# A change to a kernel

A Trainium2 kernel in Tile for eight cores. Each change is traced through the code before it is run; then its result is given, and at the end why.

## The inputs

From the reference program:

~~~python
D_MODEL = 1024
BATCH = 1
SEQ = 256
DEPTH = 2
GRID_W = 64
N_MEM = 256
HEAD_DIM = 64
N_MIX_HEADS = D_MODEL // HEAD_DIM
ML_HEADS = (3 * N_MIX_HEADS) // 8
NA_HEADS = (N_MIX_HEADS - ML_HEADS) // 2
GLA_HEADS = N_MIX_HEADS - ML_HEADS - NA_HEADS
ML_DIM = ML_HEADS * HEAD_DIM
NA_DIM = NA_HEADS * HEAD_DIM
GLA_DK = HEAD_DIM // 2
GLA_KDIM = GLA_HEADS * GLA_DK
GLA_VDIM = GLA_HEADS * HEAD_DIM
D_MIX = ML_DIM + NA_DIM + GLA_VDIM
GLA_RANK = 16
GLA_TAU = 16.0
NA_KH_MAX = 8
NA_KW = 16
ML_CHUNK = 128
GLA_CHUNK = 64
X_HEADS = 4
X_HEAD_DIM = D_MODEL // X_HEADS
D_FF = ((8 * D_MODEL // 3 + 127) // 128) * 128
EPS = 1e-6
IN_SIZES = (ML_DIM, ML_DIM, ML_DIM, ML_DIM, 4 * ML_HEADS,
            NA_DIM, NA_DIM, NA_DIM,
            GLA_KDIM, GLA_KDIM, GLA_VDIM, GLA_VDIM, 2 * GLA_RANK)
IN_COLS = sum(IN_SIZES)
kernel_name = 'hybrid_mlstm_natten_gla_encoder'
~~~

The reference program's inputs, by name, type and shape, before any split over the cores:

~~~text
x: bfloat16 [1, 256, 1024]
mem: bfloat16 [1, 256, 1024]
mix_norm_g: bfloat16 [2, 1024]
w_in: bfloat16 [2, 1024, 3512]
ml_conv_w: bfloat16 [2, 3, 768]
ml_conv_b: bfloat16 [2, 768]
ml_gate_b: bfloat16 [2, 4, 6]
ml_norm_g: bfloat16 [2, 384]
na_rpb: bfloat16 [2, 5, 15, 31]
gla_a_w2: bfloat16 [2, 2, 16, 160]
gla_a_b: bfloat16 [2, 2, 160]
gla_norm_g: bfloat16 [2, 320]
w_out: bfloat16 [2, 1024, 1024]
xattn_norm_g: bfloat16 [2, 1024]
mem_norm_g: bfloat16 [2, 1024]
w_xq: bfloat16 [2, 1024, 1024]
w_xk: bfloat16 [2, 1024, 1024]
w_xv: bfloat16 [2, 1024, 1024]
w_xo: bfloat16 [2, 1024, 1024]
ffn_norm_g: bfloat16 [2, 1024]
w_up: bfloat16 [2, 1024, 5632]
ffn_conv_w: bfloat16 [2, 3, 2816]
ffn_conv_b: bfloat16 [2, 2816]
w_down: bfloat16 [2, 2816, 1024]
final_norm_g: bfloat16 [1024]
~~~

## The kernel

This version passes the check below. Parts that the changes do not touch are left out, as marked.

~~~python
import numpy as np
import ml_dtypes
import concourse.bass as bass
from concourse import mybir
ALU = mybir.AluOpType
ACT = mybir.ActivationFunctionType
AX = mybir.AxisListType
BF = mybir.dt.bfloat16
F32 = mybir.dt.float32
F16 = mybir.dt.float16
GROUPS = [list(range(8))]
ALL = ("core_a", "core_b", "hbm")
PAIR = ("core_a", "core_b")
EPS = 1e-6
NEG = -1e30
FT = [(0, 128), (128, 128), (256, 96)]
def input_shard_spec():
    return {
        "w_out": (None, None, ALL),
        "w_xq": (None, None, PAIR),
        "w_xk": (None, None, PAIR),
        "w_xv": (None, None, PAIR),
        "w_xo": (None, PAIR, None),
        "ffn_conv_w": (None, None, ALL),
        "ffn_conv_b": (None, ALL),
        "w_down": (None, ALL, None),
    }
# ... lines 28 to 46 left out
class Kernel:
    def __init__(self, tc, ins, outs, pool, ps):
        self.tc, self.nc, self.ins, self.out = tc, tc.nc, ins, outs[0]
        self.pool, self.psp = pool, ps
        self.gate = None
    def sb(self, shape, dt=BF, name=None, bufs=None, tag=None):
        kw = {} if bufs is None else {"bufs": bufs}
        return self.pool.tile(shape, dt, name=name, tag=tag or name, **kw)
    def big(self, shape, name):
        return self.pool.tile(shape, F16, name=name, tag="big", bufs=3)
    def ps(self, shape, dt=F32):
        return self.psp.tile(shape, dt, name="mm", tag="mm", bufs=6)
    def bg(self, shape, dt=F32):
        return self.psp.tile(shape, dt, name="bg", tag="bg", bufs=2)
    def load(self, out, in_):
        i = self.nc.sync.dma_start(out=out, in_=in_)
        if self.gate is not None:
            self.after(i, self.gate, mybir.DependencyClass.Sync)
    def setup(self):
        nc, ins = self.nc, self.ins
# ... lines 67 to 69 left out
        self.W = [dict(), dict()]
        W = self.W
# ... lines 72 to 94 left out
        bmr = self.sb([128, 2, 2, 4, 64], BF, "bmr")
        small = []
        def later(out, in_):
            small.append((out, in_))
# ... lines 99 to 139 left out
        self.ident = cb[:, 0:128]
# ... lines 141 to 143 left out
        self.mf = bass.AP(cb[:].tensor, cb[:, 512:640].offset, [list(cb[:].ap[0]), [0, 2], [1, 128]])
# ... lines 145 to 147 left out
        self.onesb = self.sb([128, 256], BF, "onesb")
# ... lines 149 to 168 left out
        self.onesm = self.sb([128, 1], BF, "onesm")
# ... lines 170 to 188 left out
    def consts(self):
        nc = self.nc
        cf = self.sb([128, 128], F32, "cf")
        nc.vector.tensor_copy(cf[:], self.ident)
        self.identf = cf[:]
        self.identh_t = self.sb([128, 128], F16, "identh")
        nc.gpsimd.tensor_copy(self.identh_t[:], self.ident)
        self.identh = self.identh_t[:]
    def params(self):
        nc, R, W = self.nc, self.raw, self.W
# ... lines 199 to 210 left out
        for l in range(2):
            W[l].update(nb=nb[:, 2 + l:3 + l], nbi=nb[:, l:l + 1], ng=ngf[:, l, :, :], w2=w2f[:, l, :, :], bmr=R["bmr"][:, l],
                        cw=[v1[:, 3 * l + t:3 * l + t + 1] for t in range(3)], cb=v1[:, 6 + l:7 + l])
    def params2(self, order, order2):
        nc, W = self.nc, self.W
        p = self.ps([128, 32], BF)
        self.after(nc.tensor.transpose(p[:], self.raw["rbt"][:], self.cb[0:32, 0:32]), order)
        vc = self.sb([128, 32], F32, "vc")
        self.i_vc = nc.vector.tensor_copy(vc[:], p[:])
        self.after(self.i_vc, order2)
        self.i_yt = order
        self.gown = [vc[:, i:i + 1] for i in (0, 2, 4, 1, 3, 5)]
        self.vc = vc
        for l in range(2):
            W[l]["fb"] = [vc[0:n, 14 + 8 * k + l:15 + 8 * k + l] for k, (o, n) in enumerate(FT)]
    def load_mixer(self, l):
        nc, ins, w = self.nc, self.ins, self.W[l]
# ... lines 228 to 233 left out
        tw = self.sb([128, 8, 320], BF, f"tw{l}")
# ... lines 235 to 257 left out
    def prep_mixer(self, l):
        nc, w = self.nc, self.W[l]
        bm = self.sb([128, 2, 256], BF, f"bm{l}")
        nm = self.nat
        nb = bass.AP(nm.tensor, nm.offset, [list(nm.ap[0]), [0, 8], [1, 64]])
        nc.gpsimd.tensor_tensor(out=bm[:].rearrange("p b (r c) -> p (b r) c", r=4), in0=w["bmr"].rearrange("p b r c -> p (b r) c"), in1=nb, op=ALU.add)
        w["bm"] = bm
    def load_mem(self, l, *names):
        for nm in names:
            t = self.sb([128, 8, 256], BF, f"{nm}{l}")
            self.load(t[:], self.ins[nm][l].rearrange("(k p) c -> p k c", p=128))
            self.W[l][nm] = t
            if self.small:
                self.load(*self.small.pop(0))
    def load_rest(self, l):
        nc, ins, w = self.nc, self.ins, self.W[l]
# ... lines 274 to 279 left out
        src = ins["w_out"][l]
# ... lines 281 to 292 left out
        dn = self.sb([128, 3, 1024], BF, f"dn{l}", tag="t_dn")
# ... lines 294 to 296 left out
    def prep_ffn(self, l):
        nc, w, vc = self.nc, self.W[l], self.vc
        fd = self.sb([128, 3, 3, 128], BF, f"fd{l}")
        idb = bass.AP(self.ident.tensor, self.ident.offset, [list(self.ident.ap[0]), [0, 3], [1, 128]])
        for k in range(3):
            c = vc[:, 8 + 8 * k + 3 * l:11 + 8 * k + 3 * l]
            cb = bass.AP(c.tensor, c.offset, [list(c.ap[0]), [1, 3], [0, 128]])
            i = nc.gpsimd.tensor_tensor(out=fd[:, k, :, :], in0=idb, in1=cb, op=ALU.mult)
            self.after(i, self.i_pow)
        w["fd"] = fd
    def rsqrt(self, ms, cols, name, eps=True):
        nc = self.nc
        if eps:
            m = self.sb([128, cols], F32, name + "m", bufs=2)
            nc.gpsimd.tensor_scalar(out=m[:], in0=ms, scalar1=EPS, scalar2=None, op0=ALU.add)
            ms = m[:]
        r = self.sb([128, cols], F32, name, bufs=2)
        self.i_pow = nc.gpsimd.tensor_tensor(out=r[:], in0=ms, in1=self.mhalf[:, 0:cols], op=ALU.pow)
        return r
# ... lines 316 to 326 left out
        ss = self.sb([128, 2], F32, "ss0")
# ... lines 328 to 331 left out
        hx = self.sb([128, 8, 256], F16, "hx", bufs=2)
        lo = self.sb([128, 8, 256], F16, "hxl")
# ... lines 334 to 347 left out
    def own(self):
        nc = self.nc
        h = self.sb([128, 256], F32, "hown", bufs=2)
        p = self.ps([128, 256], BF)
        for b in range(2):
            self.after(nc.tensor.transpose(p[:, b * 128:b * 128 + 128], self.x_own[:, b, :], self.ident), self.i_yt)
        self.after(nc.vector.tensor_copy(h[:], p[:]), self.i_vc)
        self.set_h(h)
    def warm(self, func, t):
        d = self.sb([1, 1], F32, "dummy", bufs=2)
        return self.nc.scalar.activation(d[:], t[0:1, 0:1], func)
    def after(self, a, b, kind=mybir.DependencyClass.NoSync):
        self.tc.add_manual_dep(a.ins if hasattr(a, "ins") else a, (b.ins if hasattr(b, "ins") else b).name, mybir.DependencyInfo(kind, mybir.DependencyReason.DATA), reason="order")
    def busy(self, rhs, n, order=None, p=None):
        p = p or self.bg([128, 256])
        for _ in range(n):
            i = self.nc.tensor.matmul(p[:, 0:rhs.shape[-1]], lhsT=self.onesb[:, 0:128], rhs=rhs, start=True, stop=True)
            if order is not None:
                self.after(i, order)
        return i
    def rbc(self, r, name="rb", ps=None):
        nc = self.nc
        d = self.sb([128, 2, 128], F32, "dg", bufs=2)
        i, c = self.identf, r[:]
        self.i_dg = nc.vector.tensor_tensor(out=d[:], in0=bass.AP(i.tensor, i.offset, [list(i.ap[0]), [0, 2], [1, 128]]), in1=bass.AP(c.tensor, c.offset, [list(c.ap[0]), [1, 2], [0, 128]]), op=ALU.mult)
        p = (ps or self.ps)([128, 256])
        self.i_rb = nc.tensor.matmul(p[:], lhsT=self.onesf, rhs=d[:].rearrange("p b f -> p (b f)"), start=True, stop=True)
        rb = self.sb([128, 256], F32, name, bufs=(2 if name == "rb" else 1))
        self.i_rbc = nc.scalar.copy(rb[:], p[:])
        return rb
    def set_h(self, h):
        nc = self.nc
        self.h = h
        self.g = self.gown[self.stage]
        self.stage += 1
        self.hg = self.sb([128, 256], F32, "hg", bufs=2)
        self.i_set = nc.vector.tensor_scalar(out=self.hg[:], in0=h[:], scalar1=self.g, scalar2=None, op0=ALU.mult)
    def gather_h(self, p, two=False, nxt=None, fill=None):
        nc, tc = self.nc, self.tc
        n = 2 if two else 1
        hb = self.sb([128, 256], F16, "hb", bufs=2)
        nc.vector.scalar_tensor_tensor(out=hb[:], in0=p[:], scalar=self.g, in1=self.hg[:], op0=ALU.mult, op1=ALU.add)
        hf = self.sb([128, 256], F32, "hown", bufs=2)
        nc.vector.tensor_tensor(out=hf[:], in0=p[:], in1=self.h[:], op=ALU.add)
        sq = self.sb([128, 256], F16, "sq", bufs=2)
        nc.scalar.activation(sq[:], hf[:], ACT.Square)
        if two:
            hl = self.sb([128, 256], F16, "hl")
            nc.vector.scalar_tensor_tensor(out=hl[:], in0=hf[:], scalar=self.g, in1=hb[:], op0=ALU.mult, op1=ALU.subtract)
        q = self.ps([128, 2])
        for b in range(2):
            i_q = nc.tensor.matmul(q[:, b:b + 1], lhsT=sq[:, b * 128:b * 128 + 128], rhs=self.onesm[:], start=True, stop=True)
        so = self.sb([128, 2], F32, "so", bufs=2)
        nc.vector.tensor_scalar(out=so[:], in0=q[:], scalar1=EPS / 8, scalar2=None, op0=ALU.add)
        if nxt is not None:
            self.warm(nxt, so)
        if fill is not None:
            self.mem_mm(fill[0], self.mark, fill[1])
        else:
            self.busy(hb[:], 14)
        hx = self.sb([128, 8, 256], F16, "hx", bufs=2)
        st = self.sb([128, 8, 2], F32, "st", bufs=2)
        dst, src = [hx, st], [hb, so]
        if two:
            lo = self.sb([128, 8, 256], F16, "hxl")
            dst.append(lo)
            src.append(hl)
        with tc.collective(replica_groups=GROUPS, shared_outs=[d[:] for d in dst], sems=len(dst)) as cc:
            inc = [cc.remote_dma_broadcast_einops(d[:], a[:], remote_sem=c, repeat="R p f -> S p R f") for d, a, c in zip(dst, src, cc.sems)]
            for d, c, i in zip(dst, cc.sems, inc):
                cc.wait_inc(c, i, acquire=[d[:]])
        self.set_h(hf)
        ss = self.sb([128, 2], F32, "ss", bufs=2)
        nc.vector.tensor_reduce(out=ss[:], in_=st[:].rearrange("p r b -> p b r"), axis=AX.X, op=ALU.add)
        r = self.rsqrt(ss[:], 2, "r", eps=False)
        return ((hx, lo) if two else (hx,)), r
    def alltoall(self, src, f, fill=None):
        if fill is None:
            self.busy(src[:, 7, :], 12)
        else:
            self.mem_mm(1, fill, "0")
        dst = self.big([128, 8, f], f"rcv{f}")
        with self.tc.collective(replica_groups=GROUPS, shared_outs=[dst[:]], sems=1) as cc:
            (r1,) = cc.sems
            i1 = cc.remote_dma_broadcast_einops(dst[:], src[:], remote_sem=r1, rearrange="R p S f -> S p R f")
            cc.wait_inc(r1, i1, acquire=[dst[:]])
        return dst
    def mixer(self, l, hx, r):
        nc, w, tc = self.nc, self.W[l], self.tc
        precise = l == 0
        DT = F32 if precise else F16
        identd = self.identf if precise else self.identh
        xp, vt, vn = self.xpad[0], self.v[l], self.vn
        nh = len(hx)
        def feat(wt, m, nh=nh, order=None):
            p = self.ps([128, 256])
            for k in range(8):
                for a in range(nh):
                    i = nc.tensor.matmul(p[0:m, :], lhsT=wt[:, k, :], rhs=hx[a][:, k, :], start=(k == 0 and a == 0), stop=(k == 7 and a == nh - 1))
                    if order is not None:
                        self.after(i, order)
                        order = None
                    self.mark = i
            return p
        p_q2 = feat(w["fq2"], 100, order=self.i_rb if l == 0 else None)
        if l == 1:
            self.gate = self.mark
            self.load_mem(1, "w_xv")
            self.load_rest(1)
            self.gate = None
        p_q1 = feat(w["fq1"], 128)
        rb = self.rb0 if l == 0 else self.rbc(r)
        i = nc.gpsimd.tensor_copy(w["fk2"][:, :, 32:64], w["fk2"][:, :, 0:32])
        if l == 0:
            i_k2 = i
        else:
            p_k2 = feat(w["fk2"], 64, order=self.i_rb)
        rr2 = self.sb([128, 4], F32, "rr2")
        nc.vector.tensor_tensor(out=rr2[:, 0:2], in0=r[:], in1=r[:], op=ALU.mult)
# ... lines 467 to 469 left out
        if l == 0:
            self.params()
            self.after(i_k2, self.i_w2)
        zi = self.ps([128, 2, 256])
        for i in range(2):
            if l == 1 and i == 0:
                i_k2 = self.mark
            i_zi = nc.tensor.matmul(zi[:, i, :], lhsT=w["w2"][64:100, i, :], rhs=ga[64:100, :], start=True, stop=True)
            if l == 1:
                self.after(i_zi, i_k2)
        sz = self.sb([128, 256], F32, "sz")
        i_sz = nc.scalar.activation(sz[0:97, :], zi[0:97, 0, :], ACT.Softplus, scale=-1.0, bias=w["nb"][0:97, :])
        P = self.sb([128, 256], F32, "P")
        nc.vector.tensor_tensor_scan(out=P[0:97, :], data0=self.onesf_t[0:97, :], data1=sz[0:97, :], initial=0.0, op0=ALU.mult, op1=ALU.add)
        R = slice(64, 97)
        cn = self.sb([128, 1], F32, "cn")
        nc.vector.scalar_tensor_tensor(out=cn[R, :], in0=P[R, 255:256], scalar=self.sgn[R, 1:2], in1=w["nbi"][R, :], op0=ALU.mult, op1=ALU.add)
        nc.vector.tensor_tensor(out=P[96:97, :], in0=P[96:97, :], in1=sz[96:97, :], op=ALU.subtract)
        A = self.sb([128, 256], F32, "A")
        nc.vector.scalar_tensor_tensor(out=A[R, :], in0=P[R, :], scalar=self.sgn[R, 0:1], in1=zi[R, 1, :], op0=ALU.mult, op1=ALU.add)
        M = self.Mt
        nc.vector.tensor_tensor_scan(out=M[64:65, :], data0=self.zf[64:65, :], data1=A[64:65, :], initial=cn[64:65, :], op0=ALU.add, op1=ALU.max)
        nc.vector.tensor_tensor_scan(out=M[96:97, ::-1], data0=self.zf[96:97, :], data1=A[96:97, ::-1], initial=cn[96:97, :], op0=ALU.add, op1=ALU.max)
        nc.vector.tensor_tensor(out=xp[:, 1:257], in0=p_q1[:], in1=rb[:], op=ALU.mult)
        cv = self.sb([128, 256], F32, "cv")
        nc.vector.tensor_scalar(out=cv[:], in0=xp[:, 0:256], scalar1=w["cw"][0], scalar2=w["cb"], op0=ALU.mult, op1=ALU.add)
        for t in (1, 2):
            nc.vector.scalar_tensor_tensor(out=cv[:], in0=xp[:, t:t + 256], scalar=w["cw"][t], in1=cv[:], op0=ALU.mult, op1=ALU.add)
        th = self.sb([128, 256], F32, "th")
        self.after(nc.scalar.activation(th[:], cv[:], ACT.Tanh, scale=0.5), i_sz)
        qk = self.sb([64, 2, 256], DT, "qk")
        for i in range(2):
            h = slice(64 * i, 64 * i + 64)
            nc.vector.scalar_tensor_tensor(out=qk[:, i, :], in0=th[h, :], scalar=1.0, in1=cv[h, :], op0=ALU.add, op1=ALU.mult)
        if l == 0:
            p_k2 = feat(w["fk2"], 64, order=i_zi)
        p_k1 = feat(w["fk1"], 128, 1)
        xn = self.sb([64, 2, 256], F16, "xn")
        og = self.sb([128, 2, 2, 64], F32, "og")
        for b in range(2):
            p = self.ps([128, 320])
            for k in range(8):
                for a in range(nh):
                    n = 320 if a == 0 else 256
                    self.mark = nc.tensor.matmul(p[:, 0:n], lhsT=hx[a][:, k, b * 128:b * 128 + 128], rhs=w["tw"][:, k, 0:n], start=(k == 0 and a == 0), stop=(k == 7 and a == nh - 1))
            nc.scalar.activation(vt[:, b, 0, 0:64], p[:, 0:64], ACT.Copy, scale=r[:, b:b + 1])
            nc.scalar.activation(vt[:, b, 1, 0:64], p[:, 64:128], ACT.Copy, scale=rr2[:, b:b + 1])
            nc.scalar.activation(vn[:, b, 0:64], p[:, 256:320], ACT.Copy, scale=r[:, b:b + 1])
            nc.scalar.activation(og[:, b, :, :], p[:, 128:256].rearrange("p (t c) -> p t c", t=2), ACT.Copy, scale=r[:, b:b + 1])
        pS = self.ps([128, 2, 256])
        for j in range(2):
            nc.tensor.matmul(pS[:, j, :], lhsT=qk[:, 1, j * 128:j * 128 + 128], rhs=qk[:, 0, :], start=True, stop=True)
        pA = self.ps([128, 2, 2, 33])
        for b in range(2):
            nc.tensor.transpose(pA[:, 0, b, :], A[R, b * 128:b * 128 + 128], self.identf[R, R])
        av = self.sb([128, 2, 2], F32, "av")
        nc.vector.tensor_copy(av[:], pA[:, 0, :, 0:33:32])
        pm = []
        for d in range(2):
            p = self.ps([128, 3, 128])
            inv = self.invf if d == 0 else self.invb
            order = (0, 1, 1) if d == 0 else (0, 0, 1)
            for c, i in enumerate(order):
                if c != 1:
                    nc.tensor.matmul(p[:, c, :], lhsT=self.ident, rhs=inv, start=True, stop=False)
                i_pm = nc.tensor.matmul(p[:, c, :], lhsT=self.selrow[d][:], rhs=M[:, i * 128:i * 128 + 128], start=(c == 1), stop=True)
            pm.append(p)
        fl = self.sb([128, 256], F32, "fl")
        nc.vector.scalar_tensor_tensor(out=fl[R, :], in0=P[R, :], scalar=self.sgn[R, 0:1], in1=M[R, :], op0=ALU.mult, op1=ALU.subtract)
        nc.scalar.activation(fl[R, :], fl[R, :], ACT.Exp, bias=w["nbi"][R, :])
        e = self.sb([128, 2, 3, 128], F32, "e", tag="e")
        s = self.sb([128, 2, 3, 128], DT, "s")
        parts = [(0, 0, 0, 2), (0, 1, 2, 3), (1, 0, 0, 1), (1, 1, 1, 3)]
        for d, j, c0, c1 in parts:
            i_e = nc.scalar.activation(e[:, d, c0:c1, :], pm[d][:, c0:c1, :], ACT.Exp, scale=-1.0, bias=av[:, j, d:d + 1])
            i0 = 128 if (d == 0 and j == 1) else 0
            i1 = 128 if (d == 1 and j == 0) else 256
            nc.vector.scalar_tensor_tensor(out=s[:, d, c0:c1, :], in0=pS[:, j, i0:i1].rearrange("p (a f) -> p a f", f=128), scalar=1.0 / 32, in1=e[:, d, c0:c1, :], op0=ALU.mult, op1=ALU.mult)
        if l == 0:
            self.mem_prep(i_pm, i_e)
        nc.vector.tensor_tensor(out=P[32:64, :], in0=P[32:64, :], in1=sz[32:64, :], op=ALU.subtract)
        dm = self.sb([64, 1], F32, "dm")
        nc.vector.tensor_tensor(out=dm[:], in0=P[0:64, 192:193], in1=P[0:64, 64:65], op=ALU.subtract)
        Y = self.sb([64, 2, 128], F32, "Y")
        for b in range(2):
            nc.vector.tensor_scalar(out=Y[:, b, :], in0=P[0:64, b * 128:b * 128 + 128], scalar1=P[0:64, 64 + b * 128:65 + b * 128], scalar2=None, op0=ALU.subtract)
        eq = self.sb([64, 256], F32, "eq")
        ek = self.sb([64, 256], F32, "ek")
        nc.scalar.activation(ek[:], Y[:].rearrange("p b f -> p (b f)"), ACT.Exp, scale=self.sg[:, 1:2])
        nc.scalar.activation(eq[:], Y[:].rearrange("p b f -> p (b f)"), ACT.Exp, scale=self.sg[:, 0:1])
        cx = self.sb([64, 1], F32, "cx")
        nc.scalar.activation(cx[:], dm[:], ACT.Exp, scale=-1.0 / 16)
        qd = self.sb([64, 256], DT, "qd")
        kd = self.sb([64, 256], DT, "kd")
# ... lines 564 to 609 left out
        def ngb(i):
            a = w["ng"][:, i, :]
            return bass.AP(a.tensor, a.offset, [list(a.ap[0]), [0, 2], [1, 64]])
# ... lines 613 to 615 left out
        dn = self.sb([128, 2, 2], F32, "dn")
# ... lines 617 to 634 left out
        sq = self.sb([128, 2, 2, 64], F32, "hsq")
        ss = self.sb([128, 4], F32, "hss")
# ... lines 637 to 660 left out
        self.pk = self.bg([128, 256])
# ... lines 662 to 667 left out
        src, dst = [], []
# ... lines 669 to 678 left out
                dst.append(self.sb([n, 8, 256], F16, f"gl{i}", tag="mf" if i == 0 else "hxl"))
        with tc.collective(replica_groups=GROUPS, shared_outs=[d[:] for d in dst], sems=len(dst)) as cc:
            inc = [cc.remote_dma_broadcast_einops(d[:], a[:], remote_sem=c, repeat="R p f -> S p R f") for d, a, c in zip(dst, src, cc.sems)]
            for d, c, i in zip(dst, cc.sems, inc):
                cc.wait_inc(c, i, acquire=[d[:]])
        if l == 0:
            self.mem_scale(0, i_yl, 6)
# ... lines 686 to 693 left out
        mm = []
# ... lines 695 to 702 left out
        return p
    def mem_stats(self, order):
        nc = self.nc
        junk = self.big([128, 1024], "junk")
        ss = self.sb([128, 2], F32, "mss")
        for b in range(2):
            self.after(nc.scalar.activation(junk[:], self.mem_sb[:, b, :], ACT.Square, scale=1.0 / 32, accum_out=ss[:, b:b + 1]), order)
        self.mr = self.rsqrt(ss[:], 2, "mrr")
    def mem_prep(self, order, order2):
        nc = self.nc
        pr = self.bg([128, 24], BF)
        nc.tensor.transpose(pr[:], self.raw["ra"][:], self.cb[0:24, 0:24])
        mg = self.sb([128, 24], F32, "mg")
# ... lines 716 to 718 left out
        gl = self.sb([128, 24], F32, "mgd")
        nc.vector.tensor_tensor(out=gl[:], in0=gc[:], in1=mg[:], op=ALU.subtract)
        gh = self.sb([128, 24], F32, "mgh")
        nc.vector.tensor_tensor(out=gh[:], in0=gc[:], in1=gl[:], op=ALU.subtract)
        gl = self.sb([128, 24], F32, "mgl")
        nc.vector.tensor_tensor(out=gl[:], in0=mg[:], in1=gh[:], op=ALU.subtract)
        self.mg = (gh, gl)
        mt = self.sb([128, 8, 256], BF, "memT")
        self.mem_tr = [None, None]
        for k in range(0, 8, 4):
            p = self.bg([128, 4, 256], BF)
            for a in range(4):
                for b in range(2):
                    i = self.mem_tr[k // 4] = nc.tensor.transpose(p[:, a, b * 128:b * 128 + 128], self.mem_sb[:, b, (k + a) * 128:(k + a) * 128 + 128], self.ident)
                    self.after(i, order)
            for a in range(0, 4, 2):
                self.after(nc.scalar.copy(mt[:, k + a:k + a + 2, :], p[:, a:a + 2, :]), order2)
        self.memT = mt
    def mem_scale(self, l, gate=None, free=0):
        nc, mt = self.nc, self.memT
        mh = self.sb([128, 8, 256], F16, "mh", tag="xm")
        ml = self.sb([128, 8, 256], F16, "ml")
        for k in range(8):
            for t, g in zip((mh, ml), self.mg):
                i = nc.vector.tensor_scalar(out=t[:, k, :], in0=mt[:, k, :], scalar1=g[:, 8 + 8 * l + k:9 + 8 * l + k], scalar2=None, op0=ALU.mult)
                if gate is not None and k >= free:
                    self.after(i, gate)
        self.mhl = [mh, ml]
        if l == 0:
            self.mem_v(gate)
    def mem_v(self, gate):
        mh, ml = self.mhl
        mv = self.sb([128, 8, 256], F16, "mv")
        self.after(self.nc.vector.tensor_tensor(out=mv[:], in0=mh[:], in1=ml[:], op=ALU.add), gate)
        self.mhl.append(mv)
    def mem_mm(self, l, gate, part):
        nc, w = self.nc, self.W[l]
        mh, ml = self.mhl[0:2]
        mv = self.mhl[-1]
        def mm(*a, **k):
            i = nc.tensor.matmul(*a, **k)
            if gate is not None:
                self.after(i, gate)
        if "kT" not in w:
            w["kT"] = self.sb([128, 2, 256], F16, f"kT{l}")
            w["kL"] = self.sb([128, 2, 256], F16, f"kL{l}")
        kT, kL = w["kT"], w["kL"]
        for m in [m for m in range(2) if str(m) in part]:
            p = self.pk if m == l else self.bg([128, 256])
            for k in range(8):
                for a, t in enumerate((mh, ml)):
                    mm(p[:], lhsT=w["w_xk"][:, k, m * 128:m * 128 + 128], rhs=t[:, k, :], start=(k == 0 and a == 0), stop=(k == 7 and a == 1))
            kf = self.sb([128, 256], F32, "kf")
            nc.vector.tensor_tensor(out=kf[:], in0=p[:], in1=self.mrb[:], op=ALU.mult)
            nc.scalar.copy(kT[:, m, :], kf[:])
            nc.vector.tensor_tensor(out=kL[:, m, :], in0=kf[:], in1=kT[:, m, :], op=ALU.subtract)
        if "v" in part:
            v = self.sb([128, 2, 256], F16, f"xv{l}")
            w.update(xv=v)
        for m in range(2 if "v" in part else 0):
            p = self.bg([128, 256])
            for k in range(8):
                mm(p[:], lhsT=mv[:, k, m * 128:m * 128 + 128], rhs=w["w_xv"][:, k, :], start=(k == 0), stop=(k == 7))
            nc.scalar.activation(v[:, m, :], p[:], ACT.Copy, scale=self.mr[:, m:m + 1])
    def xattn(self, l, hx, r):
        nc, w = self.nc, self.W[l]
        nh = len(hx)
        hh = [t[:, :, bass.ds(self.half * 128, 128)] for t in hx]
        rh = self.sb([128, 1], F32, "rh")
        nc.vector.tensor_scalar(out=rh[:], in0=r[:, bass.ds(self.half, 1)], scalar1=1.0 / 16, scalar2=None, op0=ALU.mult)
        qT = self.sb([128, 2, 128], F16, "qT")
        qL = self.sb([128, 2, 128], F16, "qL")
        pq = [self.ps([128, 128]) for m in range(2)]
        for a in range(nh):
            for m in range(2):
                for k in range(8):
                    nc.tensor.matmul(pq[m][:], lhsT=w["w_xq"][:, k, m * 128:m * 128 + 128], rhs=hh[a][:, k, :], start=(k == 0 and a == 0), stop=(k == 7 and a == nh - 1))
        for m in range(2):
            p = pq[m]
            if m == 0:
                nc.vector.tensor_copy(qT[:, m, :], p[:])
            else:
                nc.scalar.copy(qT[:, m, :], p[:])
            if nh == 2:
                nc.vector.tensor_tensor(out=qL[:, m, :], in0=p[:], in1=qT[:, m, :], op=ALU.subtract)
        p = self.ps([128, 256])
        terms = [(qT, w["kT"]), (qT, w["kL"])] + ([(qL, w["kT"])] if nh == 2 else [])
        mm = [(a[:, m, :], b[:, m, :]) for a, b in terms for m in range(2)]
        for i, (a, b) in enumerate(mm):
            i_s = nc.tensor.matmul(p[:], lhsT=a, rhs=b, start=(i == 0), stop=(i == len(mm) - 1))
        i_s = self.busy(self.onesb[:], 8, i_s)
        mx = self.sb([128, 1], F32, "xmx")
        nc.vector.tensor_reduce(out=mx[:], in_=p[:], axis=AX.X, op=ALU.max)
        nc.vector.scalar_tensor_tensor(out=mx[:], in0=mx[:], scalar=-1.0, in1=rh[:], op0=ALU.mult, op1=ALU.mult)
        pe = self.sb([128, 256], F16, "xp")
        sm = self.sb([128, 1], F32, "xsm")
        nc.scalar.activation(pe[:], p[:], ACT.Exp, scale=rh[:, 0:1], bias=mx[:, 0:1], accum_out=sm[:, 0:1])
        nc.vector.reciprocal(sm[:], sm[:])
        dr = self.sb([128, 128], F16, "xdr")
        nc.vector.tensor_scalar(out=dr[:], in0=self.identh, scalar1=sm[:, 0:1], scalar2=None, op0=ALU.mult)
        pp = self.ps([128, 2, 128])
        for m in range(2):
            self.after(nc.tensor.matmul(pp[:, m, :], lhsT=pe[:, m * 128:m * 128 + 128], rhs=dr[:], start=True, stop=True), i_s)
        pT = self.sb([128, 2, 128], F16, "xpT")
        nc.vector.tensor_copy(pT[:], pp[:])
# ... lines 824 to 829 left out
        snd = self.big([128, 8, 128], "xsnd")
        for c in range(0, 8, 2):
# ... lines 832 to 835 left out
            if c % 4 == 0:
                i_x = nc.vector.tensor_copy(snd[:, c:c + 2, :], p[:])
            else:
                nc.scalar.copy(snd[:, c:c + 2, :], p[:])
        rcv = self.alltoall(snd, 128)
        if l == 0:
            self.mem_scale(1, i_x)
        p = self.ps([128, 256])
        for c in range(4):
            nc.tensor.matmul(p[:], lhsT=self.ident, rhs=rcv[:, 2 * c:2 * c + 2, :].rearrange("p a f -> p (a f)"), start=(c == 0), stop=(c == 3))
        return p
    def ffn(self, l, hx, r):
        nc, w = self.nc, self.W[l]
        rb = None
        ap = self.apad
        up, fd = w["up"], w["fd"]
        def feat(o, n):
            p = self.ps([128, 256])
            for k in range(8):
                self.mark = nc.tensor.matmul(p[0:n, :], lhsT=up[:, k, o:o + n], rhs=hx[0][:, k, :], start=(k == 0), stop=(k == 7))
            return p
        ge = self.sb([128, 3, 256], F32, "ge", tag="e")
        gg = self.sb([128, 3, 256], F32, "gg", tag="th")
        hd = self.sb([128, 3, 256], F16, "hd")
        for t, (o, n) in enumerate(FT):
            p = feat(o, n)
            if rb is None:
                rb = self.rbc(r)
                if l == 0:
                    self.gate = self.mark
                    self.load_mixer(1)
                    self.gate = None
            nc.vector.tensor_tensor(out=ap[0:n, t, 1:257], in0=p[0:n, :], in1=rb[0:n, :], op=ALU.mult)
        for t, (o, n) in enumerate(FT):
            pg = feat(352 + o, n)
            pc = self.ps([128, 256])
            for j in range(3):
                nc.tensor.matmul(pc[0:n, :], lhsT=fd[0:n, t, j, 0:n], rhs=ap[0:n, t, j:j + 256], start=(j == 0), stop=(j == 2))
            nc.scalar.activation(ge[0:n, t, :], pc[0:n, :], ACT.Gelu_apprx_tanh, bias=w["fb"][t])
            nc.vector.tensor_tensor(out=gg[0:n, t, :], in0=pg[0:n, :], in1=rb[0:n, :], op=ALU.mult)
            nc.vector.tensor_tensor(out=hd[0:n, t, :], in0=gg[0:n, t, :], in1=ge[0:n, t, :], op=ALU.mult)
        snd = self.big([128, 8, 256], "fsnd")
        for c in range(0, 8, 2):
            p = self.ps([128, 2, 256])
            for a in range(2):
                for t, (o, n) in enumerate(FT):
                    i_dn = nc.tensor.matmul(p[:, a, :], lhsT=w["dn"][0:n, t, (c + a) * 128:(c + a) * 128 + 128], rhs=hd[0:n, t, :], start=(t == 0), stop=(t == 2))
            if c % 4 == 0:
                nc.vector.tensor_copy(snd[:, c:c + 2, :], p[:])
            else:
                nc.scalar.copy(snd[:, c:c + 2, :], p[:])
        rcv = self.alltoall(snd, 256, i_dn if l == 0 else None)
        p = self.ps([128, 256])
        for c in range(8):
            self.mark = nc.tensor.matmul(p[:], lhsT=self.ident, rhs=rcv[:, c, :], start=(c == 0), stop=(c == 7))
        return p
    def finish(self, pu):
        nc, tc = self.nc, self.tc
        hg = self.sb([128, 256], F16, "hb", bufs=2)
        nc.vector.scalar_tensor_tensor(out=hg[:], in0=pu[:], scalar=self.g, in1=self.hg[:], op0=ALU.mult, op1=ALU.add)
        hf = self.sb([128, 256], F32, "hown", bufs=2)
        nc.vector.tensor_tensor(out=hf[:], in0=pu[:], in1=self.h[:], op=ALU.add)
        sq = self.sb([128, 256], F16, "sq", bufs=2)
        nc.scalar.activation(sq[:], hf[:], ACT.Square)
        p = self.ps([128, 2])
        for b in range(2):
            nc.tensor.matmul(p[:, b:b + 1], lhsT=sq[:, b * 128:b * 128 + 128], rhs=self.onesm[:], start=True, stop=True)
        so = self.sb([128, 2], F32, "so", bufs=2)
        nc.vector.tensor_scalar(out=so[:], in0=p[:], scalar1=EPS / 8, scalar2=None, op0=ALU.add)
        pt = self.ps([128, 2, 128], F16)
        for b in range(2):
            nc.tensor.transpose(pt[:, b, :], hg[:, b * 128:b * 128 + 128], self.identh)
        ht = self.sb([128, 2, 128], F16, "ht")
        nc.vector.tensor_copy(ht[:], pt[:])
        full = self.sb([128, 8, 256], F16, "hx", bufs=2)
        st = self.sb([128, 8, 2], F32, "st", bufs=2)
        with tc.collective(replica_groups=GROUPS, shared_outs=[full[:], st[:]], sems=2) as cc:
            r1, r2 = cc.sems
            i2 = cc.remote_dma_broadcast_einops(st[:], so[:], remote_sem=r2, repeat="R p f -> S p R f")
            i1 = cc.remote_dma_broadcast_einops(full[:], ht[:].rearrange("p b f -> p (b f)"), remote_sem=r1, repeat="R p f -> S p R f")
            cc.wait_inc(r2, i2, acquire=[st[:]])
            cc.wait_inc(r1, i1, acquire=[full[:]])
        ss = self.sb([128, 2], F32, "ss", bufs=2)
        nc.vector.tensor_reduce(out=ss[:], in_=st[:].rearrange("p r b -> p b r"), axis=AX.X, op=ALU.add)
        r = self.rsqrt(ss[:], 2, "r", eps=False)
        o = self.sb([128, 2, 8, 128], BF, "o", tag="xm")
        fv = full[:].rearrange("p r (b f) -> p b r f", b=2)
        for b in range(2):
            if b:
                nc.vector.tensor_scalar(out=o[:, b, :, :], in0=fv[:, b, :, :], scalar1=r[:, b:b + 1], scalar2=None, op0=ALU.mult)
            else:
                nc.scalar.activation(o[:, b, :, :], fv[:, b, :, :], ACT.Copy, scale=r[:, b:b + 1])
            nc.sync.dma_start(out=self.out[0, b * 128:b * 128 + 128, :], in_=o[:, b, :, :].rearrange("p r f -> p (r f)"))
    def run(self):
        self.setup()
        self.consts()
        hx, r = self.start()
        for l in range(2):
            p = self.mixer(l, hx, r)
            hx, r = self.gather_h(p, two=(l == 0), fill=(l, "v"))
            p = self.xattn(l, hx, r)
            self.prep_ffn(l)
            hx, r = self.gather_h(p, nxt=ACT.Gelu_apprx_tanh)
            if l == 0:
                self.mem_v(self.i_set)
            p = self.ffn(l, hx, r)
            if l == 0:
                hx, r = self.gather_h(p, nxt=ACT.Softplus, fill=None)
                self.prep_mixer(1)
        self.finish(p)
def kernel(tc, ins, outs):
    with tc.sbuf_pool(name="sbuf", bufs=1) as pool, tc.psum_pool(name="psum", bufs=8) as ps:
        Kernel(tc, ins, outs, pool, ps).run()
~~~

## The check

Each version is built for the chip and then run in the instruction-level simulator with its race detector on. The run must end, and the outputs must be finite and agree with the reference within bounds. A version can fail by a data race, a semaphore race, a deadlock, NaN or inf, wrong values, a read of memory that it has not written, or a refusal by the build. The simulator fills memory that was never written with NaN and refuses most reads of bytes that still belong to an earlier tile. Tile gives a tile its slot at its first write; tiles of one tag take their slots in the order in which the code first writes them, while other ready work may be reordered; a deadlock over slots is found when the kernel is built.

## Change 1, to the kernel above

~~~diff
--- before.py
+++ after.py
@@ -398,7 +398,7 @@
         for b in range(2):
             i_q = nc.tensor.matmul(q[:, b:b + 1], lhsT=sq[:, b * 128:b * 128 + 128], rhs=self.onesm[:], start=True, stop=True)
         so = self.sb([128, 2], F32, "so", bufs=2)
-        nc.vector.tensor_scalar(out=so[:], in0=q[:], scalar1=EPS / 8, scalar2=None, op0=ALU.add)
+        self.i_so = nc.vector.tensor_scalar(out=so[:], in0=q[:], scalar1=EPS / 8, scalar2=None, op0=ALU.add)
         if nxt is not None:
             self.warm(nxt, so)
         if fill is not None:
@@ -421,11 +421,37 @@
         nc.vector.tensor_reduce(out=ss[:], in_=st[:].rearrange("p r b -> p b r"), axis=AX.X, op=ALU.add)
         r = self.rsqrt(ss[:], 2, "r", eps=False)
         return ((hx, lo) if two else (hx,)), r
-    def alltoall(self, src, f, fill=None):
-        if fill is None:
-            self.busy(src[:, 7, :], 12)
-        else:
-            self.mem_mm(1, fill, "0")
+    def gather_halves(self, ps, nxt):
+        nc, tc = self.nc, self.tc
+        hf = self.sb([128, 256], F32, "hown", bufs=2)
+        sq = self.sb([128, 256], F16, "sq", bufs=2)
+        q = self.ps([128, 2])
+        so = self.sb([128, 2], F32, "so", bufs=2)
+        hb = [self.sb([128, 128], F16, f"hbh{b}") for b in range(2)]
+        for b in range(2):
+            f = slice(128 * b, 128 * b + 128)
+            nc.vector.scalar_tensor_tensor(out=hb[b][:], in0=ps[b][:], scalar=self.g, in1=self.hg[:, f], op0=ALU.mult, op1=ALU.add)
+            nc.vector.tensor_tensor(out=hf[:, f], in0=ps[b][:], in1=self.h[:, f], op=ALU.add)
+            nc.scalar.activation(sq[:, f], hf[:, f], ACT.Square)
+            nc.tensor.matmul(q[:, b:b + 1], lhsT=sq[:, f], rhs=self.onesm[:], start=True, stop=True)
+        nc.vector.tensor_scalar(out=so[:], in0=q[:], scalar1=EPS / 8, scalar2=None, op0=ALU.add)
+        self.warm(nxt, so)
+        self.busy(self.onesb[:], 12, self.mark)
+        hx = self.sb([128, 2, 8, 128], F16, "hx", bufs=2)
+        st = self.sb([128, 8, 2], F32, "st", bufs=2)
+        with tc.collective(replica_groups=GROUPS, shared_outs=[hx[:], st[:]], sems=2) as cc:
+            r1, r2 = cc.sems
+            i1 = sum(cc.remote_dma_broadcast_einops(hx[:, b], hb[b][:], remote_sem=r1, repeat="R p f -> S p R f") for b in range(2))
+            i2 = cc.remote_dma_broadcast_einops(st[:], so[:], remote_sem=r2, repeat="R p f -> S p R f")
+            cc.wait_inc(r1, i1, acquire=[hx[:]])
+            cc.wait_inc(r2, i2, acquire=[st[:]])
+        self.set_h(hf)
+        ss = self.sb([128, 2], F32, "ss", bufs=2)
+        nc.vector.tensor_reduce(out=ss[:], in_=st[:].rearrange("p r b -> p b r"), axis=AX.X, op=ALU.add)
+        r = self.rsqrt(ss[:], 2, "r", eps=False)
+        return (hx[:],), r
+    def alltoall(self, src, f):
+        self.busy(src[:, 7, :], 12)
         dst = self.big([128, 8, f], f"rcv{f}")
         with self.tc.collective(replica_groups=GROUPS, shared_outs=[dst[:]], sems=1) as cc:
             (r1,) = cc.sems
@@ -439,11 +465,13 @@
         identd = self.identf if precise else self.identh
         xp, vt, vn = self.xpad[0], self.v[l], self.vn
         nh = len(hx)
+        if l == 0:
+            hx = [t[:].rearrange("p k (b f) -> p b k f", b=2) for t in hx]
         def feat(wt, m, nh=nh, order=None):
             p = self.ps([128, 256])
             for k in range(8):
                 for a in range(nh):
-                    i = nc.tensor.matmul(p[0:m, :], lhsT=wt[:, k, :], rhs=hx[a][:, k, :], start=(k == 0 and a == 0), stop=(k == 7 and a == nh - 1))
+                    i = nc.tensor.matmul(p[0:m, :], lhsT=wt[:, k, :], rhs=hx[a][:, :, k, :], start=(k == 0 and a == 0), stop=(k == 7 and a == nh - 1))
                     if order is not None:
                         self.after(i, order)
                         order = None
@@ -511,7 +539,7 @@
             for k in range(8):
                 for a in range(nh):
                     n = 320 if a == 0 else 256
-                    self.mark = nc.tensor.matmul(p[:, 0:n], lhsT=hx[a][:, k, b * 128:b * 128 + 128], rhs=w["tw"][:, k, 0:n], start=(k == 0 and a == 0), stop=(k == 7 and a == nh - 1))
+                    self.mark = nc.tensor.matmul(p[:, 0:n], lhsT=hx[a][:, b, k, :], rhs=w["tw"][:, k, 0:n], start=(k == 0 and a == 0), stop=(k == 7 and a == nh - 1))
             nc.scalar.activation(vt[:, b, 0, 0:64], p[:, 0:64], ACT.Copy, scale=r[:, b:b + 1])
             nc.scalar.activation(vt[:, b, 1, 0:64], p[:, 64:128], ACT.Copy, scale=rr2[:, b:b + 1])
             nc.scalar.activation(vn[:, b, 0:64], p[:, 256:320], ACT.Copy, scale=r[:, b:b + 1])
@@ -751,6 +779,25 @@
         mv = self.sb([128, 8, 256], F16, "mv")
         self.after(self.nc.vector.tensor_tensor(out=mv[:], in0=mh[:], in1=ml[:], op=ALU.add), gate)
         self.mhl.append(mv)
+    def mem_k(self, l, m, p=None):
+        nc, w = self.nc, self.W[l]
+        if "kT" not in w:
+            w["kT"] = self.sb([128, 2, 256], F16, f"kT{l}")
+            w["kL"] = self.sb([128, 2, 256], F16, f"kL{l}")
+        kT, kL = w["kT"], w["kL"]
+        p = p or self.bg([128, 256])
+        def run(lo, hi, order):
+            for k in range(lo, hi):
+                for a, t in enumerate(self.mhl[0:2]):
+                    i = nc.tensor.matmul(p[:], lhsT=w["w_xk"][:, k, m * 128:m * 128 + 128], rhs=t[:, k, :], start=(k == 0 and a == 0), stop=(k == 7 and a == 1))
+                    self.after(i, order)
+            if hi == 8:
+                kf = self.sb([128, 256], F32, "kf")
+                nc.vector.tensor_tensor(out=kf[:], in0=p[:], in1=self.mrb[:], op=ALU.mult)
+                nc.scalar.copy(kT[:, m, :], kf[:])
+                nc.vector.tensor_tensor(out=kL[:, m, :], in0=kf[:], in1=kT[:, m, :], op=ALU.subtract)
+            return i
+        return run
     def mem_mm(self, l, gate, part):
         nc, w = self.nc, self.W[l]
         mh, ml = self.mhl[0:2]
@@ -759,19 +806,8 @@
             i = nc.tensor.matmul(*a, **k)
             if gate is not None:
                 self.after(i, gate)
-        if "kT" not in w:
-            w["kT"] = self.sb([128, 2, 256], F16, f"kT{l}")
-            w["kL"] = self.sb([128, 2, 256], F16, f"kL{l}")
-        kT, kL = w["kT"], w["kL"]
         for m in [m for m in range(2) if str(m) in part]:
-            p = self.pk if m == l else self.bg([128, 256])
-            for k in range(8):
-                for a, t in enumerate((mh, ml)):
-                    mm(p[:], lhsT=w["w_xk"][:, k, m * 128:m * 128 + 128], rhs=t[:, k, :], start=(k == 0 and a == 0), stop=(k == 7 and a == 1))
-            kf = self.sb([128, 256], F32, "kf")
-            nc.vector.tensor_tensor(out=kf[:], in0=p[:], in1=self.mrb[:], op=ALU.mult)
-            nc.scalar.copy(kT[:, m, :], kf[:])
-            nc.vector.tensor_tensor(out=kL[:, m, :], in0=kf[:], in1=kT[:, m, :], op=ALU.subtract)
+            self.mem_k(l, m, self.pk if m == l else None)(0, 8, gate)
         if "v" in part:
             v = self.sb([128, 2, 256], F16, f"xv{l}")
             w.update(xv=v)
@@ -874,58 +910,73 @@
             nc.scalar.activation(ge[0:n, t, :], pc[0:n, :], ACT.Gelu_apprx_tanh, bias=w["fb"][t])
             nc.vector.tensor_tensor(out=gg[0:n, t, :], in0=pg[0:n, :], in1=rb[0:n, :], op=ALU.mult)
             nc.vector.tensor_tensor(out=hd[0:n, t, :], in0=gg[0:n, t, :], in1=ge[0:n, t, :], op=ALU.mult)
-        snd = self.big([128, 8, 256], "fsnd")
-        for c in range(0, 8, 2):
-            p = self.ps([128, 2, 256])
-            for a in range(2):
-                for t, (o, n) in enumerate(FT):
-                    i_dn = nc.tensor.matmul(p[:, a, :], lhsT=w["dn"][0:n, t, (c + a) * 128:(c + a) * 128 + 128], rhs=hd[0:n, t, :], start=(t == 0), stop=(t == 2))
-            if c % 4 == 0:
-                nc.vector.tensor_copy(snd[:, c:c + 2, :], p[:])
-            else:
-                nc.scalar.copy(snd[:, c:c + 2, :], p[:])
-        rcv = self.alltoall(snd, 256, i_dn if l == 0 else None)
-        p = self.ps([128, 256])
-        for c in range(8):
-            self.mark = nc.tensor.matmul(p[:], lhsT=self.ident, rhs=rcv[:, c, :], start=(c == 0), stop=(c == 7))
-        return p
-    def finish(self, pu):
+        snd = [self.sb([128, 8, 128], F16, f"fsnd{b}", tag=("mf", "hxl")[b]) for b in range(2)]
+        rcv = [self.sb([128, 8, 128], F16, f"frcv{b}", tag=("s", "qk")[b]) for b in range(2)]
+        for b in range(2):
+            for c in range(0, 8, 2):
+                p = self.ps([128, 2, 128])
+                for a in range(2):
+                    for t, (o, n) in enumerate(FT):
+                        i_dn = nc.tensor.matmul(p[:, a, :], lhsT=w["dn"][0:n, t, (c + a) * 128:(c + a) * 128 + 128], rhs=hd[0:n, t, b * 128:b * 128 + 128], start=(t == 0), stop=(t == 2))
+                if c % 4 == 0:
+                    nc.vector.tensor_copy(snd[b][:, c:c + 2, :], p[:])
+                else:
+                    nc.scalar.copy(snd[b][:, c:c + 2, :], p[:])
+        with self.tc.collective(replica_groups=GROUPS, shared_outs=[t[:] for t in rcv], sems=2) as cc:
+            inc = [cc.remote_dma_broadcast_einops(d[:], t[:], remote_sem=c, rearrange="R p S f -> S p R f") for d, t, c in zip(rcv, snd, cc.sems)]
+            for d, c, i in zip(rcv, cc.sems, inc):
+                cc.wait_inc(c, i, acquire=[d[:]])
+        out = []
+        if l == 0:
+            fill = self.mem_k(1, 0)
+        else:
+            fill = lambda lo, hi, order: self.busy(self.onesb[:], 4, order, self.pk)
+            self.pk = self.bg([128, 256])
+        order = i_dn
+        for b in range(2):
+            order = fill(4 * b, 4 * b + 4, order)
+            p = self.ps([128, 128])
+            for c in range(8):
+                i = nc.tensor.matmul(p[:], lhsT=self.ident, rhs=rcv[b][:, c, :], start=(c == 0), stop=(c == 7))
+                self.after(i, order)
+            order = i
+            out.append(p)
+        self.mark = order
+        return out
+    def finish(self, ps):
         nc, tc = self.nc, self.tc
-        hg = self.sb([128, 256], F16, "hb", bufs=2)
-        nc.vector.scalar_tensor_tensor(out=hg[:], in0=pu[:], scalar=self.g, in1=self.hg[:], op0=ALU.mult, op1=ALU.add)
-        hf = self.sb([128, 256], F32, "hown", bufs=2)
-        nc.vector.tensor_tensor(out=hf[:], in0=pu[:], in1=self.h[:], op=ALU.add)
-        sq = self.sb([128, 256], F16, "sq", bufs=2)
-        nc.scalar.activation(sq[:], hf[:], ACT.Square)
-        p = self.ps([128, 2])
-        for b in range(2):
-            nc.tensor.matmul(p[:, b:b + 1], lhsT=sq[:, b * 128:b * 128 + 128], rhs=self.onesm[:], start=True, stop=True)
-        so = self.sb([128, 2], F32, "so", bufs=2)
-        nc.vector.tensor_scalar(out=so[:], in0=p[:], scalar1=EPS / 8, scalar2=None, op0=ALU.add)
-        pt = self.ps([128, 2, 128], F16)
-        for b in range(2):
-            nc.tensor.transpose(pt[:, b, :], hg[:, b * 128:b * 128 + 128], self.identh)
-        ht = self.sb([128, 2, 128], F16, "ht")
-        nc.vector.tensor_copy(ht[:], pt[:])
-        full = self.sb([128, 8, 256], F16, "hx", bufs=2)
-        st = self.sb([128, 8, 2], F32, "st", bufs=2)
-        with tc.collective(replica_groups=GROUPS, shared_outs=[full[:], st[:]], sems=2) as cc:
-            r1, r2 = cc.sems
-            i2 = cc.remote_dma_broadcast_einops(st[:], so[:], remote_sem=r2, repeat="R p f -> S p R f")
-            i1 = cc.remote_dma_broadcast_einops(full[:], ht[:].rearrange("p b f -> p (b f)"), remote_sem=r1, repeat="R p f -> S p R f")
-            cc.wait_inc(r2, i2, acquire=[st[:]])
-            cc.wait_inc(r1, i1, acquire=[full[:]])
-        ss = self.sb([128, 2], F32, "ss", bufs=2)
-        nc.vector.tensor_reduce(out=ss[:], in_=st[:].rearrange("p r b -> p b r"), axis=AX.X, op=ALU.add)
-        r = self.rsqrt(ss[:], 2, "r", eps=False)
-        o = self.sb([128, 2, 8, 128], BF, "o", tag="xm")
-        fv = full[:].rearrange("p r (b f) -> p b r f", b=2)
-        for b in range(2):
-            if b:
-                nc.vector.tensor_scalar(out=o[:, b, :, :], in0=fv[:, b, :, :], scalar1=r[:, b:b + 1], scalar2=None, op0=ALU.mult)
-            else:
-                nc.scalar.activation(o[:, b, :, :], fv[:, b, :, :], ACT.Copy, scale=r[:, b:b + 1])
-            nc.sync.dma_start(out=self.out[0, b * 128:b * 128 + 128, :], in_=o[:, b, :, :].rearrange("p r f -> p (r f)"))
+        src, dst = [], []
+        for b in range(2):
+            f = slice(128 * b, 128 * b + 128)
+            hf = self.sb([128, 128], F32, f"hfo{b}")
+            nc.vector.tensor_tensor(out=hf[:], in0=ps[b][:], in1=self.h[:, f], op=ALU.add)
+            hg = self.sb([128, 128], F16, f"hbh{b}")
+            nc.vector.scalar_tensor_tensor(out=hg[:], in0=ps[b][:], scalar=self.g, in1=self.hg[:, f], op0=ALU.mult, op1=ALU.add)
+            sq = self.sb([128, 128], F16, f"sqo{b}")
+            nc.scalar.activation(sq[:], hf[:], ACT.Square)
+            pt = self.ps([128, 128], F16)
+            nc.tensor.transpose(pt[:], hg[:], self.identh)
+            p = self.ps([128, 1])
+            nc.tensor.matmul(p[:], lhsT=sq[:], rhs=self.onesm[:], start=True, stop=True)
+            ht = self.sb([128, 128], F16, f"ht{b}")
+            nc.vector.tensor_copy(ht[:], pt[:])
+            so = self.sb([128, 1], F32, f"sto{b}")
+            nc.vector.tensor_scalar(out=so[:], in0=p[:], scalar1=EPS / 8, scalar2=None, op0=ALU.add)
+            src += [ht, so]
+            dst += [self.sb([128, 8, 128], F16, f"fin{b}", tag=("s", "qk")[b]), self.sb([128, 8, 1], F32, f"sti{b}")]
+        with tc.collective(replica_groups=GROUPS, shared_outs=[d[:] for d in dst], sems=4) as cc:
+            inc = [cc.remote_dma_broadcast_einops(d[:], t[:], remote_sem=c, repeat="R p f -> S p R f") for d, t, c in zip(dst, src, cc.sems)]
+            for d, c, i in zip(dst, cc.sems, inc):
+                cc.wait_inc(c, i, acquire=[d[:]])
+        for b in range(2):
+            full, st = dst[2 * b:2 * b + 2]
+            ss = self.sb([128, 1], F32, f"sso{b}")
+            nc.vector.tensor_reduce(out=ss[:], in_=st[:].rearrange("p r b -> p b r"), axis=AX.X, op=ALU.add)
+            r = self.rsqrt(ss[:], 1, f"ro{b}", eps=False)
+            o = self.sb([128, 8, 128], BF, f"o{b}", tag=("mf", "hxl")[b])
+            nc.vector.tensor_scalar(out=o[:, 0:5, :], in0=full[:, 0:5, :], scalar1=r[:, 0:1], scalar2=None, op0=ALU.mult)
+            nc.scalar.activation(o[:, 5:8, :], full[:, 5:8, :], ACT.Copy, scale=r[:, 0:1])
+            nc.sync.dma_start(out=self.out[0, b * 128:b * 128 + 128, :], in_=o[:].rearrange("p r f -> p (r f)"))
     def run(self):
         self.setup()
         self.consts()
@@ -937,10 +988,10 @@
             self.prep_ffn(l)
             hx, r = self.gather_h(p, nxt=ACT.Gelu_apprx_tanh)
             if l == 0:
-                self.mem_v(self.i_set)
+                self.mem_v(self.i_so)
             p = self.ffn(l, hx, r)
             if l == 0:
-                hx, r = self.gather_h(p, nxt=ACT.Softplus, fill=None)
+                hx, r = self.gather_halves(p, ACT.Softplus)
                 self.prep_mixer(1)
         self.finish(p)
 def kernel(tc, ins, outs):
~~~

### Trace

1. The diff, hunk by hunk.
 - `gather_h`: keeps the `so` write as `self.i_so`.
 - New `gather_halves`: tags `hown`, `sq`, `so`, `hbh0/1`, `hx` reshaped to [128,2,8,128], `st`; two semaphores.
 - `alltoall`: loses `fill`.
 - `mixer`: indexes hx as [p, b, k, f].
 - `mem_k`: split out of `mem_mm`, runnable in k ranges.
 - `ffn` tail: two halves; sends in tags `mf`/`hxl`, receives in `s`/`qk`; fill between the sums.
 - `finish`: takes two tiles, four semaphores, output tiles in `mf`/`hxl`.
 - `run`: `mem_v(self.i_so)`, `gather_halves`.

2. `i_so` and `mem_v`. `self.mem_v(self.i_so)` runs right after `gather_h(p, nxt=ACT.Gelu_apprx_tanh)`, which assigned it. Both instructions are VectorE, and the producer is earlier in program order. The new `mv` needs the old `mv` released; its readers are the "v" matmuls in the earlier `gather_h` with `fill=(0, "v")`. No cycle follows.

3. hx layout. At l=0, `rearrange("p k (b f) -> p b k f", b=2)` turns [128,8,256] into a [128,2,8,128] view. At l=1, `gather_halves` returns `(hx[:],)`, natively [p, b, R, f]. Trip k=0: `hx[a][:, :, 0, :]` is two runs of 128, 256 columns. At l=0 they are contiguous; at l=1 they step 1024. Trip k=7 starts at 896 of each half. The second use, `hx[a][:, b, k, :]`, is [128,128], the same tokens as the old `b * 128:b * 128 + 128`.

4. Is a [128,2,128] moving operand into `p[0:m, :]` of [m,256] legal? Both have 256 free elements, within the 512 limit. The SBUF page of the Trainium skill says later dims are element steps along the partition, so both strided forms encode. Whether the builder demands equal rank is not shown. Printed calls flatten, such as `rhs=d[:].rearrange("p b f -> p (b f)")`, but there merging was possible; at l=1 it is not. A small H risk remains.

5. `mem_k`. `run(0, 8, gate)` from `mem_mm` reproduces the old loop: start at k=0,a=0, stop at k=7,a=1, then `kf`, `kT`, `kL`. One difference is `self.after(i, order)` without the None guard. The printed call passes `self.mark`; mixer callers with "0" or "1" are in left-out lines, so a None gate there cannot be judged.

6. Split fill at l=0. `fill = self.mem_k(1, 0)` takes one `bg` bank. `fill(0,4,i_dn)` issues 8 matmuls, then 8 identity matmuls go into a `mm` bank, then `fill(4,8,...)` finishes the group. Does the interleaved group's `start=True` clear the open sum? The PSUM page of the Trainium skill limits the cleared bits to the bank holding the output. `bg` and `mm` are separate tiles of a bank each, so the partial sum survives. `hi == 8` holds only on the second call, so evacuation happens once. `w_xk` of layer 1 and `mhl` were already read by the replaced `mem_mm(1, fill, "0")` just before this point.

7. Fill at l=1. The lambda reads `self.pk` when called, and `self.pk = self.bg([128, 256])` precedes the first call. `busy` returns its last matmul, so `order` is never None. Every edge joins PE to PE, from later to earlier code: i_dn, fill, sum 0, fill, sum 1. That is a chain, not a cycle.

8. ffn buffers. Each half is [128,8,128] F16 = 2048 bytes. `hxl` and the `gl` tiles are 4096, `s` is 3072 at l=0, and `qk` is 2·256·4 = 2048 on 64 partitions, with allocation covering all 128. All fit. Tag order for `hxl`: start's `lo`, gl1, gather's `lo`, fsnd1, fsnd1, o1. Each predecessor's last reader precedes the next first write: xattn 0 reads `lo` before ffn 0 writes fsnd1. For `s` and `qk`: mixer 0, frcv, mixer 1, frcv, fin. The mixer readers finish before the FFN's input exists.

9. Could a peer write `frcv0` or `fin0` while this core still reads the slot? Both are in `shared_outs`, and the collective signals readiness once the slot is free, the mechanism the `hx` and `big` receives relied on. The identity matmuls read `frcv` before `fin` takes the slot; the final sums depend on them, so no reader is stranded.

10. ffn values. `snd[b][:, S, tok]` goes to core S; `rcv[b][:, R, tok]` is summed over c=0..7. `hd[0:n, t, b * 128:b * 128 + 128]` picks the matching tokens. The outputs are two [feature,128] tiles, as `ps[b]` consumers expect. `tensor_copy` and `scalar.copy` shapes are both [128,2,128].

11. `gather_halves` semaphores. `i1 = sum(...)` adds increments of two broadcasts on `r1`, and the single wait asks for the total. Could a partial arrival meet it? The DMA page of the Trainium skill warns of two in-flight DMAs sharing a semaphore when the wait is for only one of them. Here the wait is the full sum over both, and nothing reads either half earlier. It closes on `cc.wait_inc(r1, i1, acquire=[hx[:]])`, given numeric returns, as the name `inc` suggests.

12. The rest of that function. `hf` and `sq` are fully written by b=0 and b=1 before `set_h`. The `q` matmuls are single start/stop groups in separate columns; clearing bits keeps data, so q[:,0] survives. `set_h` follows the uses of the old `self.g`, `self.h` and `self.hg`. There are still six `set_h` calls against six `gown` entries.

13. `finish`. hg [feat,128 tok] transposes to an F16 PSUM tile, matching input dtype, and `ht` broadcasts to fin[tok, R, f]. `sti` is [128,8,1], reduced over r into [128,1]. `dst[2*b:2*b+2]` yields fin and sti because `dst +=` appends in that order. Columns 0:5 and 5:8 together cover 8. `o0`/`o1` follow the last fsnd tiles, whose sends are complete before their sums. PSUM: two inputs plus two `pt` and two `p` make 6 of 6 slots, none waiting on a seventh.

14. Space. The `big` tiles of 4096 bytes visible in the code go away, three slots; the new tiles are about 4 KiB. The left-out lines prevent a total, but growth is not indicated.

15. Weighing. No certain fault follows from the printed lines. Remaining doubts are the rank of the moving operand (step 4), a None gate (step 5), and the shared semaphore, the riskiest new access, closed by the wait for the total. A pass is forecast.

Verdict before the run: it passes the check (chance of passing: 75 in 100).

### Result

The version passed the check.

## Why change 1 passed

A near version deadlocked:

~~~text
concourse.bass_interp.DeadlockException: Deadlock detected!
Tile fsnd0_1157 (needed by I-1168, InstTensorCopy from kernel.py::922) is waiting for a slot of tag 'xm' of pool 'sbuf' (bufs=1); all of that tag's slots are held by mh_978.
If the tiles on a line above must be live at the same time, raise bufs= for their tag or give some of them another tag.
Core 0, ins I-1227, InstRemoteDMABroadcastHostgenTriggerAnt from kernel.py::926 deadlocked waiting for instruction I-1168, InstTensorCopy from kernel.py::922 to complete in instruction I-1227
[cut]
~~~

From that version to this one:

~~~diff
--- before.py
+++ after.py
@@ -911,6 +911,6 @@
             nc.vector.tensor_tensor(out=gg[0:n, t, :], in0=pg[0:n, :], in1=rb[0:n, :], op=ALU.mult)
             nc.vector.tensor_tensor(out=hd[0:n, t, :], in0=gg[0:n, t, :], in1=ge[0:n, t, :], op=ALU.mult)
-        snd = [self.sb([128, 8, 128], F16, f"fsnd{b}", tag=("xm", "hxl")[b]) for b in range(2)]
-        rcv = [self.sb([128, 8, 128], F16, f"frcv{b}", tag=("s", "bmr")[b]) for b in range(2)]
+        snd = [self.sb([128, 8, 128], F16, f"fsnd{b}", tag=("mf", "hxl")[b]) for b in range(2)]
+        rcv = [self.sb([128, 8, 128], F16, f"frcv{b}", tag=("s", "qk")[b]) for b in range(2)]
         for b in range(2):
             for c in range(0, 8, 2):
@@ -964,5 +964,5 @@
             nc.vector.tensor_scalar(out=so[:], in0=p[:], scalar1=EPS / 8, scalar2=None, op0=ALU.add)
             src += [ht, so]
-            dst += [self.sb([128, 8, 128], F16, f"fin{b}", tag=("s", "bmr")[b]), self.sb([128, 8, 1], F32, f"sti{b}")]
+            dst += [self.sb([128, 8, 128], F16, f"fin{b}", tag=("s", "qk")[b]), self.sb([128, 8, 1], F32, f"sti{b}")]
         with tc.collective(replica_groups=GROUPS, shared_outs=[d[:] for d in dst], sems=4) as cc:
             inc = [cc.remote_dma_broadcast_einops(d[:], t[:], remote_sem=c, repeat="R p f -> S p R f") for d, t, c in zip(dst, src, cc.sems)]
@@ -974,5 +974,5 @@
             nc.vector.tensor_reduce(out=ss[:], in_=st[:].rearrange("p r b -> p b r"), axis=AX.X, op=ALU.add)
             r = self.rsqrt(ss[:], 1, f"ro{b}", eps=False)
-            o = self.sb([128, 8, 128], BF, f"o{b}", tag=("xm", "hxl")[b])
+            o = self.sb([128, 8, 128], BF, f"o{b}", tag=("mf", "hxl")[b])
             nc.vector.tensor_scalar(out=o[:, 0:5, :], in0=full[:, 0:5, :], scalar1=r[:, 0:1], scalar2=None, op0=ALU.mult)
             nc.scalar.activation(o[:, 5:8, :], full[:, 5:8, :], ACT.Copy, scale=r[:, 0:1])
~~~

The riskiest choice is the slot for `fsnd0`, because the change also delays matmuls that read `mh`. `mem_k(1, 0)` puts its second half, `fill(4, 8, ...)`, behind the sum of half 0. That sum needs `frcv0`, hence the sending of `fsnd0`.

In the near version `fsnd0` shared tag `xm`, one slot, with `mh = self.sb([128, 8, 256], F16, "mh", tag="xm")`. The message says all of that tag's slots are held by `mh_978`; this is the layer-1 `mh`, written by `mem_scale(1, i_x)`, the last `mh` that the code writes before `fsnd0`. Its reads at k=4 to 7 wait for the sum, and the sum for `fsnd0`. So `fsnd0` would need a slot that frees only after `fsnd0` has been sent. The trigger I-1227 waits for I-1168 in the same way.

The passing line is `tag=("mf", "hxl")[b]`. The printed earlier holder of `mf` is `gl0`, received in the mixer before this FFN; its readers are in left-out lines. The rule comes from the message: a first write waits for a slot of its tag.

The near `bmr` tag also had a later reader, since `prep_mixer(1)` reads `w["bmr"]` after FFN 0 in the code; no printed edge makes that read wait for `frcv1`, the message does not name the tag, and alone it was not run.

On a chip. No chip run of this version is shown, and a pass in the simulator leaves that open.

The trace in hindsight. The forecast was right. Step 8 decided it, but it gave orders for `hxl`, `s` and `qk` and none for `mf`, the tag that replaced `xm`, on which the near version's fault turned. Step 6 saw the split fill without drawing its consequence: its second half reads `mh` past the sending of `fsnd0`.

Step 13 is false in "whose sends are complete before their sums": a core's sums wait for its own receive count, which does not show its sends to the peers complete.

Step 14 is false in "about 4 KiB": the new tags come to 2,560 bytes plus ten small slots of 32 bytes, 2,880 in all.

The pass settles the operand rank (step 4), the gate (step 5) and the summed count (step 11) for the checker. Steps 5 and 14 rested on left-out lines.

To carry over. When a tile is moved to a shared single-slot tag in a change that also delays other work, list the holder's last readers and check that none of them waits, through an ordering edge, for the new tile.
